# A change to a kernel

A Trainium2 kernel in Tile. Each change is traced through the code before it is run; then its result is given, and at the end why.

## The inputs

From the reference program:

~~~python
D_MODEL = 1024
BATCH = 1
SEQ = 256
DEPTH = 1
GLA_HEADS = 4
GLA_DK = 64
GLA_DV = 128
GLA_GATE_RANK = 16
GLA_GATE_TEMP = 16.0
GLA_CHUNK = 64
SWA_HEADS = 8
SWA_KV_HEADS = 2
SWA_HEAD_DIM = 64
SWA_WINDOW = 128
SWA_BLOCK = 128
PEER_HEADS = 8
PEER_N_KEYS = 128
PEER_N_EXPERTS = PEER_N_KEYS * PEER_N_KEYS
PEER_QUERY_DIM = 256
PEER_TOPK = 16
PEER_TOKEN_BLOCK = 128
RMS_EPS = 1e-6
GLA_QK_WIDTH = GLA_HEADS * GLA_DK
GLA_WIDTH = GLA_HEADS * GLA_DV
SWA_WIDTH = SWA_HEADS * SWA_HEAD_DIM
SWA_KV_WIDTH = SWA_KV_HEADS * SWA_HEAD_DIM
MIX_WIDTH = GLA_WIDTH + SWA_WIDTH
IN_WIDTH = 2 * GLA_QK_WIDTH + GLA_WIDTH + GLA_GATE_RANK + GLA_WIDTH + SWA_WIDTH + 2 * SWA_KV_WIDTH
DEPTH_2 = 2
N_HEADS = 8
HEAD_DIM = D_MODEL // N_HEADS
Q_LORA = 256
KV_LORA = 128
IDX_HEADS = 8
IDX_DIM = 64
IDX_TOPK_MAX = 256
N_KV_GROUPS = 2
HEADS_PER_GROUP = N_HEADS // N_KV_GROUPS
CMP_LEN = 32
CMP_STRIDE = 16
CMP_HID = 256
SLC_BLK = 64
N_SLC_MAX = 16
WIN = 512
D_FF = 4 * D_MODEL
Q_BLK = 128
def setup_inputs(seed=0):
    out = dict(first_inputs(seed))
    for name, value in second_inputs(seed + 1).items():
        if name != "x":
            out[name + "_2"] = value
    return out
def setup_inputs(seed=0):
    import zlib
    import numpy as np
    out = dict(_drawn_inputs(seed))
    spreads = {}
    factors = {'norm2_g': 3.291,
     'b_gla_alpha': 2.944,
     'gla_norm_g': 3.818,
     'swa_norm_g': 3.269,
     'g_attn_2': 2.708,
     'g_mlp_2': 15.709,
     'a_g_q_lat_2': 3.11,
     'a_g_kv_lat_2': 8.0,
     'a_g_k_idx_2': 3.164,
     'g_kv_shared_2': 200.0,
     'cmp_pos_k_2': 28.37,
     'g_final_2': 175.449,
     'cmp_pos_v_2': 64.0}
    for name, (base, spread) in spreads.items():
        noise = np.random.default_rng([zlib.crc32(name.encode()), seed]).standard_normal(out[name].shape)
        drawn = base * np.exp(spread * noise) if base else spread * noise
        out[name] = __import__('jax').numpy.asarray(drawn.astype(out[name].dtype))
    for name, factor in factors.items():
        out[name] = (out[name] * factor).astype(out[name].dtype)
    return out
~~~

## The kernel

This version passes the check below. Parts that the changes do not touch are left out, as marked.

~~~python
import itertools
from contextlib import ExitStack
import numpy as np
import concourse.bass as bass
import concourse.tile as tile
from concourse import mybir
F32 = mybir.dt.float32
F32R = mybir.dt.float32r
F16 = mybir.dt.float16
U32 = mybir.dt.uint32
AF = mybir.ActivationFunctionType
ALU = mybir.AluOpType
# ... lines 13 to 15 left out
P = 128
T = 256
D = 1024
KC = D // P
EPS = 1e-6
# ... lines 21 to 24 left out
def weight_order():
# ... lines 26 to 28 left out
    o += [("peer_u", (e,), 1024) for e in range(P)] + [("peer_v", (e,), 1024) for e in range(P)]
# ... lines 30 to 35 left out
class Kernel:
    def __init__(self, ctx, tc, ins):
        self.tc, self.nc, self.ins = tc, tc.nc, ins
        self.ctx = ctx
        self.cpool = ctx.enter_context(tc.tile_pool(name="consts", bufs=1))
        self.ring = ctx.enter_context(tc.tile_pool(name="ring", bufs=1))
        self.small = ctx.enter_context(tc.tile_pool(name="small", bufs=4))
        self.psum = ctx.enter_context(tc.tile_pool(name="psum", bufs=8, space=PSUM))
# ... lines 44 to 47 left out
        self.order, self.used, self.raw, self.made = weight_order(), 0, [], []
        self.ahead, self.calm, self.big = 2, 1, None
        self.first_big = [p[:2] for p in self.order].index(("a_w_o", (1,)))
    def ps(self):
        return self.psum.tile([P, 512], F32, name="ps", tag="ps", bufs=8)
    def fetch(self, count):
        while len(self.raw) < min(self.used + count, len(self.order)):
            n = len(self.raw)
            name, idx, cols = self.order[n]
            src = self.ins[name]
            for i in idx:
                src = src[i]
            big = self.big is not None and n >= self.first_big and (n - self.first_big) % 2 == 0
# ... lines 61 to 63 left out
            self.raw.append((pool, raw[:, :cols]))
    def prefetch(self, count):
        self.fetch(count)
        while len(self.made) < min(self.used + count, len(self.order)):
            (pool, raw), self.raw[len(self.made)] = self.raw[len(self.made)], None
            hi, lo = (pool.tile([P, 1024], F32R, name=f"w_{s}", tag=f"w_{s}", bufs=3) for s in ("hi", "lo"))
            cols = raw.shape[-1]
            self.split(raw, hi[:, :cols], lo[:, :cols])
            self.made.append((hi, lo))
    def weight(self, name, *idx, last=False):
        n = self.used
        assert self.order[n][:2] == (name, idx), (self.order[n], name, idx)
        self.prefetch(1 if last else 1 + self.ahead)
        if last:
            self.fetch(1 + self.ahead)
        self.used += 1
        w, self.made[n] = self.made[n], None
        return w
# ... lines 82 to 84 left out
        return t
    def bcast_row(self, pool, src, n, name, **kw):
        return self.load(pool, bass.AP(tensor=src.tensor, offset=src.offset, ap=[[0, P], [1, n]]), [P, n], name, **kw)
    def sumsq(self, src, out, scale=1.0):
        n = src.shape[-1]
        junk = self.small.tile([P, 512], F32, name="sq_junk", tag="sq_junk", bufs=1)
        self.nc.scalar.activation(junk[:, :n], src, AF.Square, scale=scale, accum_out=out)
    def power(self, v, n):
        r = self.small.tile([P, 8], F32, name="rstd_r")
        self.nc.gpsimd.tensor_tensor(out=r[:, :n], in0=v, in1=self.mhalf[:, :n], op=ALU.pow)
        return r[:, :n]
    def rstd(self, ssq, n, cols):
        v = self.small.tile([P, 4], F32, name="rstd_v")
        self.nc.vector.tensor_scalar(v[:, :cols], ssq, 1.0 / n, EPS, op0=ALU.mult, op1=ALU.add)
        return self.power(v[:, :cols], cols)
    def x_meansq(self, x=None, eps=EPS, tts=(0, 1)):
        nc = self.nc
        x = self.x if x is None else x
        n = len(tts)
        s = self.small.tile([P, 2, 2], F32, name="x_ssq")[:, :n]
        for i, tt in enumerate(tts):
            for h in range(2):
                self.sumsq(x[:, tt, h * 512:(h + 1) * 512], s[:, i, h:h + 1])
        v = self.small.tile([P, 2], F32, name="x_ms")[:, :n]
        nc.vector.tensor_tensor(out=v, in0=s[:, :, 0], in1=s[:, :, 1], op=ALU.add)
        nc.vector.tensor_scalar(v, v, 1.0 / D, eps, op0=ALU.mult, op1=ALU.add)
        return v
    def pair(self, pool, name, n=KC):
        return tuple(pool.tile([P, n, T], F32R, name=f"{name}_{s}") for s in ("hi", "lo"))
    def transposes(self, src, evac, chunks=range(0, KC, 2)):
        for k in chunks:
            p = self.ps().rearrange("p (k t) -> p k t", k=2)
            for kk in range(2):
                for tt in range(2):
                    self.nc.tensor.transpose(p[:, kk, tt * P:(tt + 1) * P],
                                             src[:, tt, (k + kk) * P:(k + kk + 1) * P], self.ident)
            evac(k, p)
    def x_T(self, gains, src=None):
        nc = self.nc
        def evac(k, p):
            for g, (hi, lo) in gains:
                for kk in range(2):
                    c = g[:, k + kk:k + kk + 1]
                    nc.scalar.activation(hi[:, k + kk], p[:, kk], AF.Copy, scale=c)
# ... lines 129 to 144 stand in the diff
            nc.scalar.activation(full[:, 0], p[:, 0], AF.Identity, scale=g[:, 0:1], bias=s[:, 0:1])
            nc.vector.tensor_scalar(full[:, 1], p[:, 1], g[:, 1:2], s[:, 1:2], op0=ALU.mult, op1=ALU.add)
            self.split(full, hi[:, k:k + 2], lo[:, k:k + 2])
    def split_T(self, src, out, chunks):
        hi, lo = out
        self.transposes(src, lambda k, p: self.split(p, hi[:, k:k + 2], lo[:, k:k + 2]), chunks)
    def split(self, src, hi, lo):
        self.nc.scalar.copy(hi, src)
        return self.nc.vector.tensor_tensor(out=lo, in0=src, in1=hi.bitcast(F32), op=ALU.subtract)
    def mm3(self, out, lhsT, rhs, start, stop):
        nc = self.nc
        nc.tensor.matmul(out, lhsT[0], rhs[0], start=start, stop=False)
        nc.tensor.matmul(out, lhsT[0], rhs[1], start=False, stop=False)
        nc.tensor.matmul(out, lhsT[1], rhs[0], start=False, stop=stop)
    def stationary_steps(self, name, tiles, hT, evac):
        tiles = list(tiles)
        for j0 in range(0, len(tiles), 2):
            js = tiles[j0:j0 + 2]
            p = self.ps().rearrange("p (j t) -> p j t", j=2)
            for i, j in enumerate(js):
                hi, lo = self.weight(name, *(j if isinstance(j, tuple) else (j,)))
                for k in range(KC):
                    s = slice(k * P, (k + 1) * P)
                    self.mm3(p[:, i], (hi[:, s], lo[:, s]), (hT[0][:, k], hT[1][:, k]), k == 0, k == KC - 1)
                if i < len(js) - 1:
                    yield
            evac(js, p[:, :len(js)])
            yield
    def stationary(self, name, tiles, hT, evac, fill=lambda: None):
        for _ in self.stationary_steps(name, tiles, hT, evac):
            fill()
    def moving_steps(self, name, chunks, hT, evac, calm=None):
        p = [[self.ps() for _ in range(2)] for _ in range(2)]
# ... lines 178 to 206 stand in the diff
            self.nc.vector.tensor_add(self.x[:, tt, s], self.x[:, tt, s], p)
        else:
            self.nc.vector.scalar_tensor_tensor(self.x[:, tt, s], p, scale[:, tt:tt + 1], self.x[:, tt, s],
                                                op0=ALU.mult, op1=ALU.add)
    def col_to_row(self, col, n):
        p = self.ps()
        for k in range(n // P):
            self.nc.tensor.transpose(p[:, k * P:(k + 1) * P], col[:, k:k + 1].to_broadcast([P, P]), self.ident)
        return p[:, :n]
    def gated_add(self, pool, out, x, p, gate):
        t = pool.tile([P, 512], F32, name="gated", tag="gated", bufs=2)
        self.nc.vector.tensor_mul(t, p, gate)
        self.nc.vector.tensor_add(out, x, t)
    def ada_dot(self, pool, j, bufs):
        nc = self.nc
        w = pool.tile([P, D], F32, name="w_ada", tag="w_ada", bufs=bufs)
        nc.sync.dma_start(w, self.ins["w_ada"][j])
        junk = pool.tile([P, D], F32, name="ada_junk", tag="ada_junk", bufs=1)
        nc.vector.scalar_tensor_tensor(junk, w, 1.0, self.cact, op0=ALU.mult, op1=ALU.mult,
                                       accum_out=self.mod[:, j:j + 1])
    def late_modulation(self, w, c):
        nc = self.nc
        src = self.ins["c"]
        nc.sync.dma_start(c, bass.AP(tensor=src.tensor, offset=src.offset, ap=[[0, P], [1, D]]))
        nc.scalar.activation(c, c, AF.Silu)
        yield
        for k in range(KC):
            j, t = 5 * KC + k, w[k // 4][:, k % 4]
            nc.sync.dma_start(t, self.ins["w_ada"][j])
            yield
            nc.vector.scalar_tensor_tensor(t, t, 1.0, c, op0=ALU.mult, op1=ALU.mult, accum_out=self.mod[:, j:j + 1])
        m = self.mod_col(5)
        nc.vector.tensor_add(m, m, self.b_ada[:, 5 * KC:])
    def modulation(self, pool, which, bufs=3):
        nc = self.nc
        for s in which:
            for k in range(KC):
                self.ada_dot(pool, s * KC + k, bufs)
            m = self.mod[:, s * KC:(s + 1) * KC]
            nc.vector.tensor_add(m, m, self.b_ada[:, s * KC:(s + 1) * KC])
    def first_products(self, tmp, g12, hT):
        nc, ins = self.nc, self.ins
        b_ada = self.b_ada
        nc.sync.dma_start(self.ident, ins["c_ident"])
        for tt in range(2):
# ... lines 252 to 254 left out
        b1 = tmp.tile([P, KC], F32, name="b_scale")
        nc.vector.tensor_scalar(b1, b_ada[:, KC:2 * KC], 1.0, None, op0=ALU.add)
        r = self.power(self.x_meansq(), 2)
        diag = tmp.tile([P, 2, P], F32, name="diag_r")
        for tt in range(2):
            nc.vector.tensor_scalar(diag[:, tt], self.ident, r[:, tt:tt + 1], None, op0=ALU.mult)
        out = [self.ps().rearrange("p (j t) -> p j t", j=2) for _ in range(4)]
        px = [self.ps().rearrange("p (k t) -> p k t", k=2) for _ in range(KC // 2)]
        def columns(k):
            self.ada_dot(tmp, KC + k, 8)
            self.ada_dot(tmp, k, 8)
            gs, shift = self.mod[:, KC + k:KC + k + 1], self.mod[:, k:k + 1]
            nc.vector.scalar_tensor_tensor(gs, gs, b1[:, k:k + 1], g12[:, 0, k:k + 1], op0=ALU.add, op1=ALU.mult)
            nc.vector.tensor_add(shift, shift, b_ada[:, k:k + 1])
# ... lines 269 to 271 left out
        def products(k):
            full = tmp.tile([P, T], F32, name="h_full", tag="h_full", bufs=2)
            nc.scalar.activation(full, px[k // 2][:, k % 2], AF.Identity, scale=self.mod[:, KC + k:KC + k + 1],
                                 bias=self.mod[:, k:k + 1])
            self.split(full, hT[0][:, k], hT[1][:, k])
            hi, lo = self.weight("w_in_a", k)
            for j in range(8):
                s = slice(j * P, (j + 1) * P)
                self.mm3(out[j // 2][:, j % 2], (hi[:, s], lo[:, s]), (hT[0][:, k], hT[1][:, k]),
                         k == 0 and j % 2 == 0, k == KC - 1 and j % 2 == 1)
        columns(0)
        for k in range(KC):
            if k < KC - 1:
                columns(k + 1)
            products(k)
        return out
    def mod_col(self, s):
        return self.mod[:, s * KC:(s + 1) * KC]
    def scale_gain(self, s, gain):
        m = self.mod_col(s)
        self.nc.vector.scalar_tensor_tensor(m, m, 1.0, gain, op0=ALU.add, op1=ALU.mult)
        return m
    def gate_row(self, pool, s, name, scale=1.0, tag=None):
        row = pool.tile([P, 4, D], F32, name=name, tag=tag)[:, 0] if tag else pool.tile([P, D], F32, name=name)
        for h in range(2):
            p = self.col_to_row(self.mod_col(s)[:, 4 * h:4 * h + 4], 512)
            self.nc.scalar.activation(row[:, h * 512:(h + 1) * 512], p, AF.Copy, scale=scale)
        return row
    def mixer(self, hpool, dpool, x_dram):
        nc, ins, tc = self.nc, self.ins, self.tc
        with tc.tile_pool(name="mix", bufs=1) as pool:
            self.x = pool.tile([P, 2, D], F32, name="x_res")
            c = ins["c"]
            self.cact = pool.tile([P, D], F32, name="c_act")
            nc.sync.dma_start(self.cact, bass.AP(tensor=c.tensor, offset=c.offset, ap=[[0, P], [1, D]]))
            nc.scalar.activation(self.cact, self.cact, AF.Silu)
            self.mod = self.cpool.tile([P, 48], F32, name="mod")
            self.b_ada = self.cpool.tile([P, 48], F32, name="b_ada")
            hT = self.pair(hpool, "hT")
            g12 = pool.tile([P, 2, KC], F32, name="norm_g")
            with tc.tile_pool(name="mod_h", bufs=1, side="right", reuse_waits="tile") as tmp:
                first = self.first_products(tmp, g12, hT)
            qT = pool.tile([P, 2, T], F32, name="gq")
            kT = pool.tile([P, 2, T], F32, name="gk")
            sqT = pool.tile([P, 4, T], F32, name="sq")
            skT = pool.tile([P, T], F32, name="sk")
            svT = pool.tile([P, T], F32, name="svT")
            alr = pool.tile([16, T], F32, name="alr")
            v = pool.tile([P, 2, 512], F32, name="gv")
            r = pool.tile([P, 2, 512], F32, name="gr")
            y = pool.tile([P, 2, D], F32, name="ycat")
            def evac(js, p):
                for i, j in enumerate(js):
                    q = p[:, i]
                    if j == 0:
                        nc.vector.tensor_copy(alr, q[:16])
                    elif j < 3:
                        nc.scalar.activation(qT[:, j - 1], q, AF.Copy, scale=0.125)
                    elif j < 5:
                        nc.vector.tensor_copy(kT[:, j - 3], q)
                    elif j == 5:
                        nc.scalar.copy(skT, q)
                    elif j == 6:
                        nc.scalar.copy(svT, q)
                    else:
                        nc.scalar.activation(sqT[:, j - 7], q, AF.Copy, scale=0.125)
            def evac_m(tt, h, p):
                if h == 0:
                    nc.vector.tensor_copy(v[:, tt], p)
                else:
                    nc.scalar.activation(r[:, tt], p, AF.Silu)
            with tc.tile_pool(name="gla", bufs=2, side="right", reuse_waits="tile") as gp:
                evac((0, 1), first[0])
                a = self.gla_log_decay(gp, alr)
                for i in range(1, 4):
                    evac((2 * i, 2 * i + 1), first[i])
                sq = self.stationary_steps("w_in_s", range(3), hT, lambda js, p: evac([8 + j for j in js], p))
                vr = self.moving_steps("w_in_m", range(KC), hT, evac_m)
# ... lines 350 to 356 stand in the diff
                    S, S01 = self.gla_scores(gp, a, qT, kT, fill)
                    fill(99)
                yT = self.pair(hpool, "hT")
                self.split_T(y, yT, (4, 6))
                self.gla_out(gp, S, S01, v, r, y)
            gate1 = self.gate_row(pool, 2, "gate1")
            self.bias_rows(dpool)
            self.modulation(pool, (4, 3))
# ... lines 365 to 377 stand in the diff
    def gla_log_decay(self, gp, alr):
        nc, ins = self.nc, self.ins
        wal = self.load(gp, ins["w_gla_alpha"], [16, T], "wal", bufs=1)
        bal = self.bcast_row(gp, ins["b_gla_alpha"], T, "bal", bufs=1)
        a = gp.tile([P, 2, T], F32, name="log_a", bufs=1)
        z = gp.tile([P, 2, T], F32, name="z", bufs=1)
        e = gp.tile([P, 2, T], F32, name="ez", bufs=1)
        p = self.ps().rearrange("p (t c) -> p t c", t=2)
        for tt in range(2):
            nc.tensor.matmul(p[:, tt], alr[:, tt * P:(tt + 1) * P], wal, start=True, stop=True)
        nc.vector.tensor_add(z, p, bal[:, None, :].to_broadcast([P, 2, T]))
        nc.vector.scalar_tensor_tensor(e, z, -1.0, z, op0=ALU.mult, op1=ALU.min)
        nc.scalar.activation(e, e, AF.Exp)
        nc.scalar.activation(e, e, AF.Ln, bias=1.0)
        nc.vector.scalar_tensor_tensor(a, z, 0.0, e, op0=ALU.min, op1=ALU.subtract)
        return a
    def gla_scores(self, gp, a, qT, kT, fill):
        nc, ins = self.nc, self.ins
        seg = self.load(gp, ins["c_seg"], [P, 9, P], "seg", bufs=1)
        mask = self.load(gp, ins["c_gmask"], [P, 8, P], "gmask", bufs=1)
        S = [gp.tile([P, 2, 2, P], F32, name=f"gS{h}", bufs=1) for h in range(2)]
        S01 = [gp.tile([P, 2, P], F32, name=f"gSx{h}", bufs=1) for h in range(2)]
        for h in range(2):
            nc.gpsimd.memset(S[h], 0.0)
        def scores(h, ks, qs, pairs):
            ps = self.ps().rearrange("p (c i t) -> p c i t", c=2, i=2)
            rr = slice(h * 64, h * 64 + 64)
            for n, (c, c2) in enumerate(pairs):
                for i in range(2):
                    nc.tensor.matmul(ps[:, n, i], ks[rr, i, c * P:(c + 1) * P], qs[rr, i, c2 * P:(c2 + 1) * P],
                                     start=True, stop=True)
            return ps
        def keep(level, ks, qs):
            m = mask[:, level].bitcast(U32)[:, None, :].to_broadcast([P, 4, P])
            for h in range(2):
                ps = scores(h, ks, qs, ((0, 0), (1, 1)))
                nc.vector.copy_predicated(S[h].rearrange("p c i t -> p (c i) t"), m,
                                          ps.rearrange("p c i t -> p (c i) t"))
        def decayed(lv):
            pe = self.ps().rearrange("p (i t) -> p i t", i=2)
            for i in range(2):
                for c in range(2):
                    m = seg[:, lv] if lv < 7 else seg[:, 7 + c]
                    nc.tensor.matmul(pe[:, i, c * P:(c + 1) * P], a[:, c, i * P:(i + 1) * P], m, start=True, stop=True)
            ex = gp.tile([P, 2, T], F32, name="gex")
# ... lines 423 to 441 left out
    def gla_out(self, gp, S, S01, v, r, y):
        nc, ins = self.nc, self.ins
        gn = self.bcast_row(gp, ins["gla_norm_g"], 512, "gla_g", bufs=1)
        for tt in range(2):
            nc.vector.tensor_mul(r[:, tt], r[:, tt], gn)
        for tt in range(2):
            po = self.ps().rearrange("p (h d) -> p h d", h=4)
            for h in range(4):
                i, hh = divmod(h, 2)
                if tt == 1:
                    nc.tensor.matmul(po[:, h], S01[hh][:, i], v[:, 0, h * P:(h + 1) * P], start=True, stop=False)
                nc.tensor.matmul(po[:, h], S[hh][:, tt, i], v[:, tt, h * P:(h + 1) * P], start=(tt == 0), stop=True)
            ssq = self.small.tile([P, 4], F32, name="gssq")
            for h in range(4):
                self.sumsq(po[:, h], ssq[:, h:h + 1])
            rs = self.rstd(ssq, P, 4)
            for h in range(4):
                s = slice(h * P, (h + 1) * P)
                nc.vector.scalar_tensor_tensor(y[:, tt, s], po[:, h], rs[:, h:h + 1], r[:, tt, s],
                                               op0=ALU.mult, op1=ALU.mult)
    def swa_steps(self, sp, sqT, skT, svT, y):
# ... lines 463 to 471 left out
        for tt in range(2):
# ... lines 473 to 508 left out
        def values(b):
            po = self.ps().rearrange("p (h d) -> p h d", h=8)
            for h in range(8):
                kv = h // 4
                for ch in range(b + 1):
                    nc.tensor.matmul(po[:, h], probs_T[b][:, ch, h], sv[:, ch, kv * 64:(kv + 1) * 64],
                                     start=(ch == 0), stop=(ch == b))
            o = sp.tile([P, 8, 64], F32, name=f"swa_o{b}")
            nc.vector.tensor_tensor(out=o, in0=po, in1=dens[b][:, :, None].to_broadcast([P, 8, 64]), op=ALU.mult)
# ... lines 518 to 522 left out
        for stage, b in ((scores, 0), (scores, 1), (transposed, 0), (values, 0), (transposed, 1), (values, 1)):
            stage(b)
            yield
    def experts(self, hpool, pool, gpool, hT, x_dram):
        nc, ins, tc = self.nc, self.ins, self.tc
        parts = hpool.tile([P, 4, T], F16, name="slot_parts")
        acts = [pool.tile([P, 16, T], F32, name=f"acts{o}", tag=f"acts{o}") for o in range(5)]
        def up(o, i, fill=lambda: None):
            p = self.ps().rearrange("p (e t) -> p e t", e=2)
            for j in range(2):
                hi, lo = self.weight("peer_u", 16 * o + 2 * i + j)
                for k in range(KC):
                    s = slice(k * P, (k + 1) * P)
                    self.mm3(p[:, j], (hi[:, s], lo[:, s]), (hT[0][:, k], hT[1][:, k]), k == 0, k == KC - 1)
                fill()
            nc.scalar.activation(acts[o][:, 2 * i:2 * i + 2], p, AF.Gelu)
        def gate(half, t0):
            ts = slice(t0, t0 + 8)
            A = gp.tile([P, P, 8], F16, name="oh_row", bufs=2)
            nc.vector.tensor_tensor(out=A, in0=iota.rearrange("p h e t -> p (h e) t"),
                                    in1=parts[:, 3, None, ts].to_broadcast([P, P, 8]), op=ALU.is_equal)
            B0 = gp.tile([P, 64, 8], F16, name="oh_col")
            nc.vector.tensor_tensor(out=B0, in0=iota[:, half],
                                    in1=parts[:, 2, None, ts].to_broadcast([P, 64, 8]), op=ALU.is_equal)
            B = gp.tile([P, 2, 64, 8], F16, name="oh_gate", bufs=2)
            nc.vector.tensor_tensor(out=B, in0=B0[:, None].to_broadcast([P, 2, 64, 8]),
                                    in1=parts[:, :2, None, ts].to_broadcast([P, 2, 64, 8]), op=ALU.mult)
            p = self.ps().rearrange("p (t e) -> p t e", t=8)
            for t in range(8):
                for n in range(2):
                    nc.tensor.matmul(p[:, t], A[:, :, t], B[:, n, :, t], start=(n == 0), stop=(n == 1))
            for q in range(4):
                a = acts[4 * half + q][:, :, ts]
                nc.vector.tensor_tensor(out=a, in0=a, in1=p[:, :, 16 * q:16 * q + 16].rearrange("p t e -> p e t"),
                                        op=ALU.mult)
        po = []
        def down(o, i):
            if not po:
                po.extend([[self.ps() for _ in range(2)] for _ in range(2)])
            first = o == i == 0
            for j0, n in ((0, 2), (2, 2)) if first else ((0, 4),):
                if first and j0 == 0:
                    w = gp.tile([P, 4, T], F32R, name="w_act_first")
                else:
                    w = hpool.tile([P, KC, T], F32R, name="w_act", tag=("hT_hi", "hT_lo")[i % 2], bufs=1)
                e = 4 * i + j0
# ... lines 569 to 575 stand in the diff
            def fill():
                nonlocal credit
                credit += 1.3
                while steps and credit >= steps[0][0] / 2:
                    cost, step = steps.pop(0)
                    credit -= cost
                    step()
                credit = min(credit, 2.0)
            with tc.manual_schedule(engines={mybir.EngineType.DVE}):
                self.route(rp, hT, parts, steps, fill)
                for n in range(32):
                    up(n // 8, n % 8, fill)
            assert not steps, steps
        gp = gpool()
        acts += [gp.tile([P, 16, T], F32, name=f"acts{o}", tag=f"acts{o}") for o in range(5, 8)]
        iota = gp.tile([P, 2, 64, 8], F16, name="iota_t")
        nc.gpsimd.iota(iota, pattern=[[64, 2], [1, 64], [0, 8]], base=0, channel_multiplier=0,
                       allow_small_or_imprecise_dtypes=True)
        for n in range(32):
            if n:
                gate(0, 8 * n)
            up(4 + n // 8, n % 8)
            if n == 0:
                gate(0, 0)
        for n in range(16):
            if n:
                gate(1, 16 * n)
                gate(1, 16 * n + 8)
            down(n // 4, n % 4)
            if n == 0:
                gate(1, 0)
                gate(1, 8)
        for n in range(16):
            lo = down(4 + n // 4, n % 4)
            if n == 2:
                free = [pool.tile([P, 4, D], F32, name="w_ada_late", tag=f"acts{o}") for o in range(3)]
                late = self.late_modulation(free[:2], free[2][:, 0])
            if n >= 2:
                with tc.issue_after(lo.ins):
                    next(late, None)
            if n == 13:
                gate2 = self.gate_row(gp, 5, "gate2", 1.0 / GATE_SCALE, tag="acts5")
        x = []
        for tt in range(2):
            for h in range(2):
                x.append(gp.tile([P, 512], F32, name="x_old", tag=("oh_row", "oh_gate")[tt], bufs=2))
                nc.sync.dma_start(x[-1], x_dram[tt][:, h * 512:(h + 1) * 512])
        return po, x, gate2
    def route(self, rp, hT, parts, steps, fill):
# ... lines 625 to 633 left out
        def top16(rows):
            for src, vals, idx in rows:
                nc.vector.max(out=vals[:, :8], in_=src)
            for src, vals, idx in rows:
                nc.vector.max_index(out=idx[:, :8], in_max=vals[:, :8], in_values=src)
            for src, vals, idx in rows:
                nc.vector.match_replace(out=src, in_to_replace=vals[:, :8], in_values=src, imm_value=-3e38)
            for src, vals, idx in rows:
                nc.vector.max(out=vals[:, 8:], in_=src)
            for src, vals, idx in rows:
                nc.vector.max_index(out=idx[:, 8:], in_max=vals[:, 8:], in_values=src)
        def first(n):
            h, side = divmod(n, 2)
            top16([(s_all[:, tt, n], top[:, tt, side, h], topi[:, tt, side, h]) for tt in range(2)])
        def second(h):
            rows = []
            for tt in range(2):
# ... lines 651 to 653 left out
                rows.append((cand.rearrange("p a b -> p (a b)"), best[:, tt, h], besti[:, tt, h]))
            top16(rows)
        waiting = []
        def scores(n, q):
            side = n % 2
            ps = self.ps().rearrange("p (t n) -> p t n", t=4)
            for tt in range(2):
                nc.tensor.matmul(ps[:, tt], q[:, tt * P:(tt + 1) * P], keys[:, side], start=True, stop=True)
            nc.scalar.copy(s_all[:, :, n], ps[:, :2])
            steps.append((2.0, lambda: first(n)))
            if side == 1:
                steps.append((4.0, lambda: second(n // 2)))
        def queries(js, p):
            q = rp.tile([P, 2, T], F32, name="pq", bufs=2)
            nc.scalar.copy(q, p)
            waiting.append((js, q))
            if len(waiting) == 2:
                flush()
        def flush():
            js, q = waiting.pop(0)
            for i, j in enumerate(js):
                scores(j, q[:, i])
        self.stationary("w_peer_q", range(16), hT, queries, fill)
# ... lines 677 to 686 left out
        def lookup(tt, side):
            oh = rp.tile([P, 8, 16, 16], F32, name="lookup", bufs=2)
            flat = oh.rearrange("p h s a -> p (h s) a")
            rank = rankf[:, tt, side].rearrange("p h s -> p (h s)")[:, :, None].to_broadcast([P, P, 16])
            key = topf[:, tt, side, :, None, :].to_broadcast([P, 8, 16, 16])
            out = nat[:, side, tt].rearrange("p h s -> p (h s)")
# ... lines 693 to 706 left out
        def to_slots(w):
# ... lines 708 to 710 left out
            if w < 2:
                nc.scalar.copy(parts[:, 3 - w], p)
                return
            nc.scalar.activation(parts[:, 0], p, AF.Copy, scale=GATE_SCALE)
            nc.vector.scalar_tensor_tensor(parts[:, 1], p, GATE_SCALE, parts[:, 0], op0=ALU.mult, op1=ALU.subtract)
        steps.extend(((0.5, exps), (0.6, lambda: ranks(0)), (0.6, lambda: ranks(1))))
        looks = [lookup(tt, side) for tt in range(2) for side in range(2)]
        steps.extend((2.3, looks[i][n]) for n in range(3) for i in (0, 1))
        steps.append((1.0, softmax))
        steps.extend((2.3, looks[i][n]) for n in range(3) for i in (2, 3))
        steps.extend((0.3, lambda w=w: to_slots(w)) for w in (2, 0, 1))
    def run(self, out):
        nc, ins, tc = self.nc, self.ins, self.tc
        pool = lambda name, **kw: tc.tile_pool(name=name, bufs=1, reuse_waits="tile", **kw)
        with ExitStack() as late:
            dpool = self.ctx.enter_context(pool("dram", space=DRAM))
            with pool("h") as hpool:
                x_dram = dpool.tile([2, P, D], F32, name="x_mid")
                hT = self.mixer(hpool, dpool, x_dram)
                with pool("acts") as apool:
                    gpool = lambda: late.enter_context(pool("gates", side="right"))
                    po, x_old, gate2 = self.experts(hpool, apool, gpool, hT, x_dram)
# ... lines 733 to 735 left out
            h2 = self.pair(xpool, "hT")
            self.distance_bias(xpool)
            with pool("block_end") as ep:
                fg = self.bcast_row(ep, ins["final_g"], D, "final_g")
                xp = ep.tile([P, 2, D], F32, name="x_pre")
                for tt in range(2):
                    for h in range(2):
                        s = slice(h * 512, (h + 1) * 512)
                        self.gated_add(ep, xp[:, tt, s], x_old[2 * tt + h], po[tt][h], gate2[:, s])
# ... lines 745 to 750 left out
                ms, var = self.x_meansq(xp), self.x_meansq(xg, 0.0)
                r = self.power(ms, 2)
                for tt in range(2):
                    nc.scalar.activation(self.x[:, tt], xg[:, tt], AF.Copy, scale=r[:, tt:tt + 1])
                nc.vector.reciprocal(ms, ms)
                nc.vector.tensor_mul(var, var, ms)
# ... lines 757 to 765 left out
    def bias_rows(self, dpool):
        nc, ins, tc = self.nc, self.ins, self.tc
        self.bias_dram = dpool.tile([8, P, 384], F32, name="bias_dram")
        with tc.tile_pool(name="rel", bufs=1, side="right", reuse_waits="tile") as tmp:
            rb = tmp.tile([33, 8], F32, name="rel_bias")
            nc.vector.memset(rb[32:33], NEG)
            nc.sync.dma_start(rb[:32], ins["rel_bias"])
            oh = self.load(tmp, ins["c_bucket"], [33, 384], "bucket")
            p = self.ps()
            nc.tensor.matmul(p[:8, :384], rb, oh, start=True, stop=True)
            row = tmp.tile([8, 384], F32, name="bias_row")
# ... lines 777 to 783 left out
    def softmax_rows(self, L, mx, weight=None, floor=None):
        nc = self.nc
        n = L.shape[1]
        if floor is None:
# ... lines 788 to 793 left out
        if floor is not None:
            nc.vector.tensor_scalar(den, den, 1e-30, None, op0=ALU.max)
        nc.vector.reciprocal(den, den)
        if weight is not None:
            nc.vector.tensor_mul(den, den, weight)
# ... lines 799 to 805 left out
    def rows_T(self, pool, L):
        nc = self.nc
        out = []
        for ch in range(L.shape[2] // P):
# ... lines 810 to 814 left out
            out.append(pT.rearrange("p h q -> p (h q)"))
        return out
    def latent_attention(self, xpool, hT, var):
        nc, ins, tc = self.nc, self.ins, self.tc
        with tc.tile_pool(name="dsa", bufs=1, reuse_waits="tile") as pool:
# ... lines 820 to 825 left out
            rx = self.power(var, 2)
            eps = self.small.tile([P, 2], F32, name="lat_eps")
            nc.vector.tensor_scalar(eps, var, EPS, None, op0=ALU.mult)
            pr = [self.ps() for _ in range(2)]
            for k2 in range(4):
                hi, lo = self.weight("a_w_in", k2, last=k2 > 1)
                for kk in range(2):
                    k = 2 * k2 + kk
                    s = slice(kk * 456, (kk + 1) * 456)
                    for tt in range(2):
                        t = slice(tt * P, (tt + 1) * P)
                        self.mm3(pr[tt][:, :456], (hT[0][:, k, t], hT[1][:, k, t]), (hi[:, s], lo[:, s]),
# ... lines 838 to 847 left out
            parts = ((0, 256), (256, 128), (384, 64))
            ms = self.small.tile([P, 2, 3], F32, name="lat_ms")
            for tt in range(2):
                for i, (s0, n) in enumerate(parts):
                    self.sumsq(pr[tt][:, s0:s0 + n], ms[:, tt, i:i + 1], n ** -0.5)
            nc.vector.tensor_tensor(out=ms, in0=ms, in1=eps[:, :, None].to_broadcast([P, 2, 3]), op=ALU.add)
            r = self.power(ms.rearrange("p t i -> p (t i)"), 6)
# ... lines 855 to 869 left out
            def proj(w, n, evac):
                for j in range(0, n, 2):
# ... lines 872 to 876 left out
                    evac(j, p)
# ... lines 878 to 880 left out
            for qb in range(2):
# ... lines 882 to 885 left out
                for half, h0 in itertools.product(range(2), range(0, 8, 2 * per)):
# ... lines 887 to 889 left out
                    for i, h in enumerate(heads):
# ... lines 891 to 894 left out
                    for i, h in enumerate(heads):
                        nc.vector.scalar_tensor_tensor(w, rl[:, i], widx[:, qb, h:h + 1], prev, op0=ALU.mult, op1=ALU.add)
                        prev = w
                keepers.append(w)
# ... lines 899 to 915 left out
            for h0 in (0, 4):
                for qb in (1, 0):
                    S = P * (qb + 1)
                    per = 512 // S
                    for i0 in range(h0, h0 + 4, per):
                        p = biased.pop((qb, i0), None)
                        if p is None:
# ... lines 923 to 927 left out
            self.prefetch(5)
            olT = pool.tile([P, 8, T], F32, name="o_latT")
            oT = self.pair(xpool, "hT")
            for h0 in (0, 4):
                for qb in (1, 0):
# ... lines 933 to 938 left out
                    po = self.ps()
                    for ch, pT in enumerate(self.rows_T(pool, L)):
                        nc.tensor.matmul(po, lat[:, ch, 256:384], pT, start=(ch == 0), stop=(ch == qb))
                    nc.scalar.copy(olT[:, h0:h0 + 4, qb * P:(qb + 1) * P], po.rearrange("p (h q) -> p h q", h=4))
# ... lines 943 to 948 left out
    def mlp(self, xpool, layer, gain):
        nc, ins, tc = self.nc, self.ins, self.tc
        with tc.tile_pool(name="mlp", bufs=1, reuse_waits="tile") as pool:
            hT = self.pair(xpool, "hT")
            self.x_T([(self.gains[:, gain], hT)])
            rx2 = self.small.tile([P, 2], F32, name="x_rms2")
            nc.vector.reciprocal(rx2, self.x_meansq())
            u = self.pair(pool, "u", 32)
            def evac(js, p):
                j = slice(js[0][1], js[0][1] + 2)
                r = pool.tile([P, 2, T], F32, name="mlp_r", tag="mlp_r", bufs=2)
                nc.scalar.activation(r, p, AF.Relu)
                nc.scalar.activation(u[0][:, j], r, AF.Square)
                sq = pool.tile([P, 2, T], F32, name="mlp_sq", tag="mlp_sq", bufs=2)
                nc.vector.tensor_mul(sq, r, r)
                nc.vector.tensor_tensor(out=u[1][:, j], in0=sq, in1=u[0][:, j].bitcast(F32), op=ALU.subtract)
            self.stationary("w_up", [(layer, j) for j in range(32)], hT, evac)
            self.moving("w_down", [(layer, k) for k in range(32)], u, lambda tt, h, p: self.add_to_x(tt, h, p, rx2))
    def sparse_attention(self, xpool):
        nc, ins, tc = self.nc, self.ins, self.tc
        with tc.tile_pool(name="nsa", bufs=1, reuse_waits="tile") as pool:
            hkv, hq = self.pair(xpool, "hT"), self.pair(pool, "h_q")
            self.x_T([(self.gains[:, 2], hkv), (self.gains[:, 3], hq)])
            rx = self.power(self.x_meansq(), 2)
# ... lines 973 to 1002 left out
            self.stationary("w_kv_s", range(8), hkv, lambda js, p: [evac_k(j, p[:, i]) for i, j in enumerate(js)])
            pv = [self.ps() for _ in range(2)]
            for k2 in range(4):
                hi, lo = self.weight("w_kv_m", k2)
                for kk in range(2):
                    k = 2 * k2 + kk
                    s = slice(kk * 512, (kk + 1) * 512)
# ... lines 1010 to 1015 left out
            for i in range(2):
                pc = self.ps()[:, :256]
                for l4 in range(8):
                    w = self.weight("cmp_w1", i, l4)
# ... lines 1020 to 1053 left out
            oT = self.pair(xpool, "hT")
            def scores(n):
# ... lines 1056 to 1068 left out
                self.softmax_rows(L, mx, weight=gate(g, 1 + br)[:, qb])
            def transposed(n):
                weights_T[n] = self.rows_T(pool, weights.pop(n))
            def values(n):
# ... lines 1073 to 1075 left out
                po = sums[g, qb]
                for ch, pT in enumerate(weights_T.pop(n)):
                    nc.tensor.matmul(po, vs[:, ch, (2 * br + g) * P:(2 * br + g + 1) * P], pT,
                                     start=(br == 0 and ch == 0), stop=False)
                if br == 1:
                    nc.tensor.matmul(po, vc[g], cmp_T[g, qb], start=False, stop=True)
                    o = po.rearrange("p (h q) -> p h q", h=4)
# ... lines 1083 to 1113 left out
            def evac_q(js, p):
                for i, j in enumerate(js):
# ... lines 1116 to 1123 left out
                elif js[0] == 6:
# ... lines 1125 to 1128 left out
            for n in range(8):
# ... lines 1130 to 1135 left out
                elif n == 2:
# ... lines 1137 to 1139 left out
    def pair_cols(self, pool, name, n):
        return tuple(pool.tile([P, n], F32R, name=f"{name}_{s}") for s in ("hi", "lo"))
    def finish(self, out):
        nc, tc = self.nc, self.tc
        with tc.tile_pool(name="fin", bufs=1) as pool:
            g = self.bcast_row(pool, self.ins["g_final"], D, "g_fin")
            r = self.power(self.x_meansq(), 2)
# ... lines 1147 to 1153 left out
def _constants():
# ... lines 1155 to 1158 left out
    for m in GLA_LEVELS:
# ... lines 1160 to 1163 left out
        seg.append(same & np.where(s1, (second[:, None] == 1) & (u <= t), (second[:, None] == 0) & (u > t)))
        mask.append(same & (second[:, None] == 0) & s1)
    seg.append(i[:, None] > i[None, :])
    seg.append(i[:, None] <= i[None, :])
    mask.append(i[:, None] == i[None, :])
# ... lines 1169 to 1182 left out
def _arrays(inp):
# ... lines 1184 to 1205 left out
    a["peer_v"] = g["peer_v"].reshape(P, P, D).transpose(1, 0, 2)
# ... lines 1207 to 1246 left out
~~~

## The check

Each version is built for the chip and then run in the instruction-level simulator with its race detector on. The run must end, and the outputs must be finite and agree with the reference within bounds. A version can fail by a data race, a semaphore race, a deadlock, NaN or inf, wrong values, a read of memory that it has not written, or a refusal by the build. The simulator fills memory that was never written with NaN and refuses most reads of bytes that still belong to an earlier tile. Tile gives a tile its slot at its first write; tiles of one tag take their slots in the order in which the code first writes them, while other ready work may be reordered; a deadlock over slots is found when the kernel is built.

## Change 1, to the kernel above

~~~diff
--- before.py
+++ after.py
@@ -129,16 +129,28 @@
                     nc.vector.scalar_tensor_tensor(lo[:, k + kk], p[:, kk], c, hi[:, k + kk].bitcast(F32),
                                                    op0=ALU.mult, op1=ALU.subtract)
         self.transposes(self.x if src is None else src, evac)
-    def modulated_T(self, pool, gs, shift, out):
+    def modulated_T(self, pool, steps, gs, shift, out):
         nc = self.nc
         hi, lo = out
         xr = pool.tile([P, 2, D], F32, name="x_normed")
-        ps = [self.ps().rearrange("p (k t) -> p k t", k=2) for _ in range(KC // 2)]
-        for tt in range(2):
-            r = self.power(self.x_meansq(tts=(tt,)), 1)
+        ps = []
+        def meansq(tt):
+            ms = self.x_meansq(tts=(tt,))
+            return self.power(ms, 1)
+        def norm(tt, r):
             nc.vector.tensor_scalar(xr[:, tt], self.x[:, tt], r, None, op0=ALU.mult)
             for k in range(KC):
+                if tt == 0 and k % 2 == 0:
+                    ps.append(self.ps().rearrange("p (k t) -> p k t", k=2))
                 nc.tensor.transpose(ps[k // 2][:, k % 2, tt * P:(tt + 1) * P], xr[:, tt, k * P:(k + 1) * P], self.ident)
+        r = {}
+        for tt, h in steps:
+            if (tt, h) == (1, 0):
+                r[0] = meansq(0)
+            elif (tt, h) == (1, 1):
+                norm(0, r[0])
+        norm(1, meansq(1))
+        self.prefetch(2)
         for k, p in zip(range(0, KC, 2), ps):
             full = pool.tile([P, 2, T], F32, name="h_full", tag="h_full", bufs=2)
             g, s = gs[:, k:k + 2], shift[:, k:k + 2]
@@ -178,29 +190,35 @@
         for n, c in enumerate(chunks):
             idx = c if isinstance(c, tuple) else (c,)
             w = self.weight(name, *idx, last=n >= len(chunks) - (calm or self.calm))
-            self.moving_step(p, (hT[0][:, idx[-1]], hT[1][:, idx[-1]]), n, len(chunks), w, evac)
-            yield
+            last = self.moving_step(p, (hT[0][:, idx[-1]], hT[1][:, idx[-1]]), n, len(chunks), w)
+            if n < len(chunks) - 1:
+                yield
+            for tt, h in last:
+                evac(tt, h, p[tt][h])
+                yield tt, h
     def moving(self, name, chunks, hT, evac):
         for _ in self.moving_steps(name, chunks, hT, evac):
             pass
-    def moving_step(self, p, x, k, n, w, evac):
+    def moving_step(self, p, x, k, n, w):
         if k == n - 2:
             self.held = x, w
-            return
+            return ()
         passes = ((0, 0), (0, 1), (1, 0))
+        parts = {k: (x, w)} if k < n - 1 else {k - 1: self.held, k: (x, w)}
+        def products(tt, h, kk, a, b):
+            x, w = parts[kk]
+            self.nc.tensor.matmul(p[tt][h], x[a][:, tt * P:(tt + 1) * P], w[b][:, h * 512:(h + 1) * 512],
+                                  start=(kk == 0 and a == 0 and b == 0), stop=(kk == n - 1 and a == 1))
         if k < n - 1:
-            parts = {k: (x, w)}
-            todo = [(tt, h, k, a, b) for tt in range(2) for a, b in passes for h in range(2)]
-        else:
-            parts = {k - 1: self.held, k: (x, w)}
-            todo = [(tt, h, kk, a, b) for tt in range(2) for h in range(2) for kk in (k - 1, k) for a, b in passes]
-        for tt, h, kk, a, b in todo:
-            x, w = parts[kk]
-            stop = kk == n - 1 and a == 1
-            self.nc.tensor.matmul(p[tt][h], x[a][:, tt * P:(tt + 1) * P], w[b][:, h * 512:(h + 1) * 512],
-                                  start=(kk == 0 and a == 0 and b == 0), stop=stop)
-            if stop and evac is not None:
-                evac(tt, h, p[tt][h])
+            for tt, (a, b), h in itertools.product(range(2), passes, range(2)):
+                products(tt, h, k, a, b)
+            return ()
+        def banks():
+            for tt, h in itertools.product(range(2), range(2)):
+                for kk, (a, b) in itertools.product((k - 1, k), passes):
+                    products(tt, h, kk, a, b)
+                yield tt, h
+        return banks()
     def add_to_x(self, tt, h, p, scale=None):
         s = slice(h * 512, (h + 1) * 512)
         if scale is None:
@@ -350,7 +368,7 @@
                 with tc.tile_pool(name="swa", bufs=1) as sp:
                     swa = self.swa_steps(sp, sqT, skT, svT, y)
                     self.modulation(pool, (2,))
-                    order = iter((sq, sq, sq, swa, vr, swa, vr, swa, vr, swa, vr, swa, vr, swa, vr, vr, vr))
+                    order = iter((sq, sq, sq, swa, vr, swa, vr, swa, vr, swa, vr, swa, vr, swa, vr, vr, vr, vr, vr, vr))
                     def fill(count=2):
                         for g in itertools.islice(order, count):
                             next(g)
@@ -365,13 +383,15 @@
             half = lambda h: slice(h * 512, (h + 1) * 512)
             steps = self.moving_steps("w_out", W_OUT_ORDER, yT, lambda tt, h, p: self.gated_add(
                 pool, self.x[:, tt, half(h)], self.x[:, tt, half(h)], p, gate1[:, half(h)]), 3)
-            for n, _ in enumerate(steps):
-                if n == 3:
-                    self.split_T(y, yT, (0, 2))
             self.scale_gain(4, g12[:, 1])
-            hT = self.pair(hpool, "hT")
-            with tc.tile_pool(name="mod_h2", bufs=1, side="right", reuse_waits="tile") as tmp:
-                self.modulated_T(tmp, self.mod_col(4), self.mod_col(3), hT)
+            with tc.manual_schedule(engines={mybir.EngineType.DVE, mybir.EngineType.Activation}):
+                for n in range(7):
+                    next(steps)
+                    if n == 3:
+                        self.split_T(y, yT, (0, 2))
+                hT = self.pair(hpool, "hT")
+                with tc.tile_pool(name="mod_h2", bufs=1, side="right", reuse_waits="tile") as tmp:
+                    self.modulated_T(tmp, steps, self.mod_col(4), self.mod_col(3), hT)
             for tt in range(2):
                 nc.sync.dma_start(x_dram[tt], self.x[:, tt])
         return hT
@@ -569,7 +589,8 @@
                 lo = self.split(acts[o][:, e:e + n], w[:, :n], w[:, n:2 * n])
                 for j in range(n):
                     e = 16 * o + 4 * i + j0 + j
-                    self.moving_step(po, (w[:, j], w[:, n + j]), e, P, self.weight("peer_v", e, last=e == P - 1), None)
+                    for _ in self.moving_step(po, (w[:, j], w[:, n + j]), e, P, self.weight("peer_v", e, last=e == P - 1)):
+                        pass
             return lo
         with tc.tile_pool(name="route", bufs=1, side="right", reuse_waits="tile") as rp:
             steps, credit = [], 0.0
~~~

### Trace

1. Hunks in order.
 - `modulated_T`: takes `steps`, allocates its four `ps` tiles lazily, splits work into `meansq`/`norm`, adds `self.prefetch(2)` (tags `w_hi`/`w_lo`, 3 slots).
 - `moving_steps`/`moving_step`: the last chunk returns a generator of four banks; evacuation and yields move to the caller.
 - `mixer` `order`: three more `vr` entries.
 - `mixer` `w_out` part: `scale_gain` moves up; DVE and Activation get `manual_schedule`; seven explicit `next(steps)`, the rest inside `modulated_T`; the third `hT` pair and pool `mod_h2` are created earlier.
 - `down`: loops over what `moving_step` returns.

2. `moving_step`, run by hand with n = 8. For k = 0..5, `parts = {k: (x, w)}`, 12 matmuls in the order tt, pass, h, as before. k = 6 stores `self.held = x, w` and returns `()`. k = 7 builds `{6: self.held, 7: (x, w)}` at the call, since `moving_step` itself has no `yield`; only `banks()` is lazy. Could a later chunk overwrite what `banks()` reads? `parts` is a local closure, and a later write to `self.held` rebinds the attribute only. Each bank gets kk = 6 then 7, passes (0,0),(0,1),(1,0). `start` is true only for kk = 0, a = b = 0; `stop` needs kk = 7 and a = 1, the last product of the bank. `products` rebinds local `x, w` from `parts[kk]`, so no name leaks. Flags match the removed code.

3. `moving_steps`, yields. n = 0..6 yield once each, the `for tt, h in last` over `()` yielding nothing. At n = 7 there is no early yield; each bank does matmuls, `evac`, then `yield tt, h`. That makes 7 + 4 = 11 yields for eight chunks, where it was 8. Does `order` consume them all? Old `vr` entries: five between `swa` entries, then three after the sixth `swa`: 8. New: 11. The eleventh `next` returns after `evac_m` of bank (1,1), so `v` and `r` are complete. One entry fewer would leave `r[:, 1]` half unwritten; eleven is exact, and a twelfth would raise StopIteration. `fill(99)` drains the rest before `gla_out`. `moving` exhausts the generator with 31 + 4 yields for `w_down`.

4. Weight slots for `vr`. `calm` is 1, so n = 6 calls `prefetch(3)` and makes relative weights 6, 7, 8; 8 takes the slot of 5, whose matmuls are issued. n = 7 is `last`: `prefetch(1)` makes nothing. Weight 6, held, keeps its slot until `banks()` has run. The next weight call is `w_out`'s, after `fill(99)`, so none can demand the slot of 6 before its matmuls are traced.

5. The `w_out` loop. Whether `W_OUT_ORDER` has eight entries stands in left-out lines; `MIX_WIDTH` = 1024 gives 1024/128 = 8 chunks. `for n in range(7): next(steps)` consumes the yields of chunks 0..6; `split_T(y, yT, (0, 2))` still follows the fourth. `modulated_T` then resumes at chunk 7 and gets (0,0), (0,1), (1,0), (1,1).

6. Is `x` complete when it is normed? The yield of (1,0) comes after `gated_add` on (0,0), (0,1), (1,0), so `meansq(0)` reads a finished `x[:, 0]`. At (1,1), `norm(0, r[0])` uses the earlier `rstd_r`. After the loop, `norm(1, meansq(1))` follows all four adds. `r[0]` is set one step before it is read. `rstd_r`, `x_ssq` and `x_ms` have four slots and two live instances here.

7. PSUM. `w_out` holds four of eight `ps` slots; `split_T` uses two and frees them. `norm(0)` appends at k = 0, 2, 4, 6, giving four tiles, total 8 at most even with all `w_out` banks live. By then all four evacuations precede it in code. `ps[k // 2]` exists at k = 1 because k = 0 appended it; `norm(1)` appends nothing. Transposes write column ranges `tt * P` inside `k % 2`, disjoint and in the same tt, k order as before. The Trainium skill says a fp32 transpose does set written bits, and accumulation is controlled by each matmul's flags; the transpose calls themselves are unchanged and cover every column once.

8. Deadlock under the manual order? DVE and ACT now run as traced. Question: does any such instruction need a slot released only by something traced later? `calm` = 3: chunk 4 makes relative 4, 5, 6; chunks 5 and 6 make none; chunk 7's `prefetch(1)` makes 7 into the slot of 4, already used. Held weight 6 is not disturbed. With a smaller calm, chunk 6's split would still take only the slot of 5. Then `self.prefetch(2)` with `used` = 8 makes 8 and 9 into the slots of 5 and 6. It is traced after the `for tt, h in steps` loop is exhausted, so both weights' matmuls are traced earlier. Their raws were requested: chunk 7's `fetch(3)` with `used` = 7 extends `raw` to ten. The next `weight` makes 10 into the slot of 7, finished. No backward edge.

9. Other slots in that order. `gated` (2 slots) is freed by each add. `h_full` (2 slots) is freed by each `split`. `sq_junk` has one slot, written only by ACT. The Pool `pow` depends on the DVE add traced before it, and DVE's `norm` on that pow; between them DVE does only the (1,1) `gated_add`, which needs matmuls alone. No cycle among ACT, DVE, Pool and PE.

10. Third `hT` pair. It shares the single `hT_hi`/`hT_lo` slot with `yT`, and `pair` is now called before chunk 6 and 7's matmuls read `yT`. Does the new tile displace `yT`? The slot is given at first write, and that write is the `split` after `prefetch(2)`, traced behind every `yT` read. Closed.

11. `mod_h2` and `scale_gain`. The pool opens on the right after `rel` closes; its contents are unchanged at `x_normed` 8 KiB plus two `h_full` of 2 KiB. `scale_gain(4)` follows `modulation(pool, (4, 3))`, which writes those columns, and `g12` is read as before; chunk matmuls do not touch `mod`.

12. Data hazards: ACT squares `x[:, 0]` while DVE adds into `x[:, 1]`, disjoint bytes. Each `gated_add` reads its own bank while PE fills another bank, so the collision rule of the Trainium skill's PSUM page is not met.

13. `down`: e runs 0..127, n = 128. e = 126 returns `()`; e = 127 returns `banks()`, which the loop exhausts, giving all products. Other e run eagerly and return `()`. `lo` is still returned. The held `w` of e = 126 is in the same `w_act` tile as e = 127.

14. Weighing. No certain fault appears. Possible trouble is confined to left-out lines that might count yields of `moving_steps`, and to the builder's handling of a pool within `manual_schedule` on Activation. The riskiest new access is the split of `prefetch(2)` into the slot of held weight 6; it closes because `for tt, h in steps` is exhausted before `self.prefetch(2)`. The forecast is a pass.

Verdict before the run: it passes the check (chance of passing: 85 in 100).

### Result

The version passed the check.

## Why change 1 passed

A near version read memory that it had not written, or went out of bounds:

~~~text
RuntimeError: Attempt to read data for sbuf tensor gr_511 (id: 101) accessed memory that's uninitialized
~~~

From that version to this one:

~~~diff
--- before.py
+++ after.py
@@ -369,5 +369,5 @@
                     swa = self.swa_steps(sp, sqT, skT, svT, y)
                     self.modulation(pool, (2,))
-                    order = iter((sq, sq, sq, swa, vr, swa, vr, swa, vr, swa, vr, swa, vr, swa, vr, vr, vr))
+                    order = iter((sq, sq, sq, swa, vr, swa, vr, swa, vr, swa, vr, swa, vr, swa, vr, vr, vr, vr, vr, vr))
                     def fill(count=2):
                         for g in itertools.islice(order, count):
~~~

The change moves evacuation out of `moving_step`. At the last chunk `moving_steps` now runs `evac(tt, h, p[tt][h])` and `yield tt, h` once per bank, so a caller must resume the generator 7 + 4 = 11 times for eight chunks, where 8 sufficed before. The place most easily broken is the one caller that resumes it by a counted list: `order` in `mixer`. The line that keeps it right is the new `order`, whose `vr` entries number 5 + 6 = 11; `fill(99)` drains them before `gla_out` reads `v` and `r`.

The near version differs only in that line. Its 5 + 3 = 8 entries stop after the first bank, (0, 0). The evacuations of (0, 1), (1, 0) and (1, 1) are never traced, so `r[:, 0]`, `v[:, 1]` and `r[:, 1]` are never written. `gla_out` loads `gn` and then first reads `r` in `nc.vector.tensor_mul(r[:, tt], r[:, tt], gn)`, and the message names `gr_511`, the tile `name="gr"`: uninitialized.

The other consumers are not counted short: `moving` exhausts the generator, and `w_out` takes seven steps, then `for tt, h in steps` takes the rest. The deciding rule comes from the code (generator yields) and the message (unwritten reads are refused).

On a chip. No chip run of this version is shown, and a pass in the simulator leaves that open.

The trace in hindsight. The forecast was right. Step 3 decided it: it counted 11 yields against 11 `vr` entries.

Step 3 is false in "One entry fewer would leave `r[:, 1]` half unwritten": `evac_m` with h = 1 writes all of `r[:, tt]`, so ten entries would leave `r[:, 1]` wholly unwritten.

Step 4 is inexact in "makes relative weights 6, 7, 8", and step 8 in "chunk 4 makes relative 4, 5, 6": the calls before had already made the first two, so each call makes only the last, 8 and 6. The slots named there are still right.

Steps 5 and 8 rested on left-out lines for `W_OUT_ORDER`'s length. The pass settles that and the doubt over the pool inside `manual_schedule` for this check.

To carry over. When a change adds yields to a generator, recount every caller that resumes it a fixed number of times, and check that the last resume covers the last evacuation before its tile is read.
